# A change to a kernel

A Trainium2 kernel in raw Bass. Each change is traced through the code before it is run; then its result is given, and at the end why.

## The inputs

From the reference program:

~~~python
D_MODEL = 1024
BATCH = 1
SEQ = 512
DEPTH = 2
DEC_BATCH = 1
DEC_SEQ = 512
PAST_LEN = 128
N_META = 16
N_MIXERS = 2
N_ATTN_LAYERS = (DEPTH + 1) // 2
N_SSD_LAYERS = DEPTH // 2
EPS = 1e-6
MLA_HEADS = 16
QK_NOPE_DIM = 64
QK_ROPE_DIM = 32
QK_HEAD_DIM = QK_NOPE_DIM + QK_ROPE_DIM
V_HEAD_DIM = 64
Q_LORA_RANK = 384
KV_LORA_RANK = 256
ROPE_BASE = 10000.0
Q_BLOCK = 128
D_INNER = 2 * D_MODEL
SSD_HEAD_DIM = 64
SSD_HEADS = D_INNER // SSD_HEAD_DIM
SSD_GROUPS = 4
HEADS_PER_GROUP = SSD_HEADS // SSD_GROUPS
D_STATE = 128
D_CONV = 5
CONV_DIM = D_INNER + 2 * SSD_GROUPS * D_STATE
CHUNK = 128
META_PAD = CHUNK - N_META
FFN_HIDDEN = -(-8 * D_MODEL // (3 * 256)) * 256
kernel_name = 'hybrid_mla_ssd_encoder'
~~~

The reference program's inputs, by name, type and shape:

~~~text
x_prompt: float32 [1, 512, 1024]
x_sample: float32 [1, 512, 1024]
meta_tokens: float32 [16, 1024]
mix_norm: float32 [2, 1024]
ffn_norm: float32 [2, 1024]
mla_w_in: float32 [1, 1024, 672]
mla_q_norm: float32 [1, 384]
mla_kv_norm: float32 [1, 256]
mla_w_q_up: float32 [1, 384, 1536]
mla_w_kv_up: float32 [1, 256, 2048]
mla_q_head_norm: float32 [1, 96]
mla_k_head_norm: float32 [1, 96]
mla_w_out: float32 [1, 1024, 1024]
ssd_w_in: float32 [1, 1024, 5184]
ssd_conv_w: float32 [1, 5, 3072]
ssd_conv_b: float32 [1, 3072]
ssd_dt_bias: float32 [1, 2, 32]
ssd_a_log: float32 [1, 2, 32]
ssd_d: float32 [1, 32]
ssd_norm: float32 [1, 2048]
ssd_w_out: float32 [1, 2048, 1024]
ffn_w_gate: float32 [2, 1024, 2816]
ffn_w_up: float32 [2, 1024, 2816]
ffn_w_down: float32 [2, 2816, 1024]
final_norm: float32 [1024]
~~~

## The kernel

This version passes the check below. Parts that the changes do not touch are left out, as marked.

~~~python
import math
from contextlib import ExitStack, contextmanager
import numpy as np
import concourse.bass as bass
from concourse import mybir
F32 = mybir.dt.float32
F32R = mybir.dt.float32r
I32 = mybir.dt.int32
ALU = mybir.AluOpType
ACT = mybir.ActivationFunctionType
AX_X = mybir.AxisListType.X
AX_XY = mybir.AxisListType.XY
P = 128
D_MODEL = 1024
N_META = 16
SEQ = 512
NSEQ = 2
L = N_META + SEQ
T = NSEQ * L
# ... lines 20 to 22 left out
NB = 3
NT = T // NB
CB = NC // NB
KD = D_MODEL // P
EPS = 1e-6
HEADS, NOPE, ROPE, VD = 16, 64, 32, 64
QK = NOPE + ROPE
PAIRS = HEADS // 2
Q_RANK, KV_RANK = 384, 256
KQ, KKV = Q_RANK // P, KV_RANK // P
D_INNER, GROUPS, D_STATE, D_CONV, SHEADS, SP_ = 2048, 4, 128, 5, 32, 64
# ... lines 34 to 39 left out
F_STEP = 2
F_STEPS = F_TILES // F_STEP
BLK = 8
CK = 128
CPS = SEQ // CK
WIN = NSEQ * CPS
WINS = WIN + NSEQ
HALF = 4
# ... lines 48 to 53 left out
CW = 106
KB = 5
KW = NSEQ * KB
QHALF = L // 2
PER_HEAD = NSEQ * KB
A_SCORE, A_TURN, A_OUT, A_PREP, A_STAT = 0, 2, 4, 5, 7
TURN_DVE = 3
# ... lines 61 to 66 stand in the diff
U_FFN = F_TILES * 3
U_DT = 1
U_SSD_IN = CONV_TILES + Z_TILES
# ... lines 70 to 94 left out
C_IDENT, C_PAIR, C_UPPER, C_LOWER, C_ONES, C_STRICT_LOWER, C_STRICT_UPPER, C_MASK = (P * k for k in range(8))
B_LAST = 1
M_QE, M_QO, M_KE, M_KO, M_ROPE = range(5)
NCONST = C_MASK + 5
S_R1, S_V, S_TMP = 0, 1, 2
K_R1, K_R1SQ, K_A, K_B, K_A2, K_B2, K_RR, K_V, K_TMP, K_QS, K_KF, K_BV, K_RB = 0, 1, 2, 3, 4, 5, 6, 7, 9, 11, 13, 15, 16
INPUTS = ("x", "w", "cols", "rows", "const", "trig")
class Counts:
# ... lines 103 to 110 left out
    def want(self, sem, k=1):
        self.seen[sem.name] = self.seen.get(sem.name, 0) + k
        return self._value(0, sem)
    def ahead(self, sem, k=1):
        return self._value(0, sem) + k
    def adds(self, sem, k=1):
        self.made[sem.name] = self.made.get(sem.name, 0) + k
        return k
    def given(self, sem):
        assert self.made.get(sem.name, 0) > 0
        return self._value(1, sem)
# ... lines 122 to 136 left out
def banks(ap):
    return ap.rearrange("p (b n) -> p b n", b=NB)
def seqs(ap):
    return ap.rearrange("p (s n) -> p s n", s=NSEQ)
def key_start(w):
# ... lines 142 to 149 stand in the diff
            stats.append(("k", nxt // 2))
        stats.append(("q", nxt))
        if nxt % 4 == 0:
            prep.append(("v", nxt // 4, 0))
        prep += [("ks", nxt, s) for s in both]
# ... lines 155 to 162 left out
PREP, STATS = prep_orders()
# ... lines 164 to 166 left out
def window_start(w):
    return w // CPS * L + N_META + w % CPS * CK if w < WIN else (w - WIN) * L
def real(ap):
    return seqs(ap)[:, :, N_META:]
def encoder(nc, tensors):
    base = ExitStack()
    def sem(name):
        return base.enter_context(nc.semaphore(name))
    def sb(name, shape, dt=F32, stack=None):
        return (stack or base).enter_context(nc.sbuf_tensor(name, shape, dt))
    x_d, w_d, cols_d, rows_d, const_d, trig_d, out_d = (tensors[n] for n in INPUTS + ("out",))
# ... lines 178 to 183 left out
    Whi = [sb(f"Whi{s}", [P, BLK, P], F32R) for s in range(2)]
    Wlo = [sb(f"Wlo{s}", [P, BLK, P], F32R) for s in range(2)]
# ... lines 186 to 189 left out
    TOK = sb("TOK", [CW, 17, KW])
    SQ = sb("SQ", [P, T])
    SS = sb("SS", [P, T])
    RMS = sb("RMS", [P, T])
    RT = sb("RT", [P, 3, WINS])
    KS = sb("KS", [CW, 2, KW])
# ... lines 196 to 198 left out
    pair_sum = const[:, C_PAIR:C_PAIR + P]
    upper = const[:, C_UPPER:C_UPPER + P]
    lower = const[:, C_LOWER:C_LOWER + P]
    strict_lower = const[:, C_STRICT_LOWER:C_STRICT_LOWER + P]
    is_meta = upper[:, N_META - 1:N_META]
    one = const[:, C_ONES:C_ONES + 1]
    ones = const[:, C_ONES:C_ONES + P]
    def mask(k, n=1):
        return const[:, C_MASK + k:C_MASK + k + n]
    def col(name, k=0, n=1):
        return cols[:, COLS[name] + k:COLS[name] + k + n]
    def stat(k):
        return STAT[:, k, :]
    def tok(k, n=1):
        return TOK[:, k, :] if n == 1 else TOK[:, k:k + n, :]
    low = ExitStack()
    Uhi, Ulo = sb("Uhi", [P, KD, T], F32R, low), sb("Ulo", [P, KD, T], F32R, low)
    with ExitStack() as s:
        Chi, Clo = sb("Chi", [P, KQ + KKV, T], F32R, s), sb("Clo", [P, KQ + KKV, T], F32R, s)
        KR = [sb(f"KR{h}", [P, T], F32, s) for h in range(2)]
        with ExitStack() as s2:
            SSQ = [sb(f"SSQ{k}", [P, T], F32, s2) for k in range(2)]
            CF = [sb(f"CF{k}", [P, T], F32, s2) for k in range(2)]
        with ExitStack() as s2:
# ... lines 223 to 229 stand in the diff
    with ExitStack() as s:
        GATE, SILU, HID = (sb(n, [P, T], F32, s) for n in ("GATE", "SILU", "HID"))
# ... lines 232 to 276 left out
    LHS, X, BCH, CCH = [LHS0, LHS1], [X0, X1], [BCH0, BCH1], [CCH0, CCH1]
    SQRING = (SS, SQ, GATE, SILU)
    TA, TB = ([t[:, k * GC:(k + 1) * GC] for k in range(2)] for t in (SQ, SS))
    KX = RMS[:, 0:GC]
    with ExitStack() as s:
        QHI, QLO, KHI, KLO = ([sb(f"{n}{h}", [P, T], F32R, s) for h in range(2)] for n in ("QHI", "QLO", "KHI", "KLO"))
        V = [sb(f"V{k}", [CW, KW, 2, P], F32, s) for k in range(2)]
# ... lines 284 to 289 stand in the diff
        return ap.rearrange("p (h n) -> p h n", h=HPG)
    def heads(table, d, w, i):
# ... lines 292 to 302 left out
    def piece(b, c, width, parts=CH, at=0):
# ... lines 304 to 309 left out
    to_scalar = [sem(f"to_scalar{b}") for b in range(2)]
    grp_free = [sem(f"grp_free{b}") for b in range(2)]
    vec_steps, act_steps, pool_steps = sem("vec_steps"), sem("act_steps"), sem("pool_steps")
# ... lines 313 to 315 left out
    hi_ready, u_ready = sem("hi_ready"), sem("u_ready")
    sq_full, sq_free, sum_ready = sem("sq_full"), sem("sq_free"), sem("sum_ready")
    stat_full, row_ready = sem("stat_full"), sem("row_ready")
    scan_free = sem("scan_free")
    rms_ready = sem("rms_ready")
    trig_in, rope_sq, rope_ready = sem("trig_in"), sem("rope_sq"), sem("rope_ready")
    prep_full, prep_taken, stats_full, stats_taken = (sem(n) for n in ("prep_full", "prep_taken", "stats_full", "stats_taken"))
    q_squared, k_squared, q_turned, kr_taken = (sem(n) for n in ("q_squared", "k_squared", "q_turned", "kr_taken"))
# ... lines 324 to 334 left out
    z_full, z_taken, z_out = sem("z_full"), sem("z_taken"), [sem(f"z_out{k}") for k in range(4)]
# ... lines 336 to 343 left out
    xw_ready, s_full, dec_ready, s_taken = (sem(n) for n in ("xw_ready", "s_full", "dec_ready", "s_taken"))
    o_full, o_taken, kx_done, s2_ready = (sem(n) for n in ("o_full", "o_taken", "kx_done", "s2_ready"))
# ... lines 346 to 351 stand in the diff
    block = base.enter_context(nc.Block())
    @block.sync
    def _(sp):
# ... lines 355 to 366 left out
        def load_out(n):
            v, u = V_OUT + n, U0_SSD_OUT + n // (NSEQ * CPS) * CPS + n % CPS // 2
            sp.wait_ge(w_full[v % 2], c.want(w_full[v % 2]))
            at = n % 2 * HALF * P
# ... lines 371 to 373 left out
        def load_groups(i):
            g, s, k = i // NSEQ, i % NSEQ, i % 2
            cs, at = slice(s * CPS, (s + 1) * CPS), s * L + N_META
# ... lines 377 to 436 left out
        for group in range(GROUPS):
# ... lines 438 to 579 left out
    def _(pe):
        c = Counts()
        now = {"slot": None, "release": None}
        def mm(out, lhsT, rhs, start=True, stop=True):
            ins = pe.matmul(out, lhsT, rhs, start=start, stop=stop, skip_group_check=True)
            if now["release"] is not None:
                ins.then_inc(w_free[now["release"]], c.adds(w_free[now["release"]]))
                now["release"] = None
            return ins
# ... lines 589 to 592 left out
        def product(out, blocks, Xhi, Xlo, kts, ready=None, inside=None):
            last = len(kts) - 1
            for j, (blk, kt) in enumerate(zip(blocks, kts)):
                if ready is not None:
                    pe.wait_ge(ready, c.want(ready))
                for p, (W, X) in enumerate(((Whi, Xhi), (Whi, Xlo), (Wlo, Xhi))):
                    for n in range(NB):
                        ins = mm(out[:, n, :], W[now["slot"]][:, blk, :], X[:, kt, n * NT:(n + 1) * NT],
                                 start=(j == 0 and p == 0), stop=(j == last and p == 2))
                if inside is not None and j < last:
                    inside(j)
            return ins
        def real_product(out, blocks, Xhi, Xlo, kts, at, ready=None, inside=None):
# ... lines 606 to 641 left out
        def sums_by_part(bank, k, src, rhs, w0=0, w1=KW):
            n = rhs.shape[1]
            for w in range(w0, w1):
                ins = mm(PS[0:CW, bank, k * KW:(k + n) * KW].rearrange("p (k w) -> p k w", w=KW)[:, :, w],
                         src[:, key_start(w):key_start(w) + CW], rhs)
            return ins
# ... lines 648 to 653 left out
        def spread_rms(b):
            pe.wait_ge(row_ready, c.want(row_ready))
            pe.wait_ge(grp_free[b], c.want(grp_free[b]))
            for ch in range(NC):
                ins = mm(piece(b, ch, CH, P), STAT[0:CH, S_R1, ch:ch + 1].broadcast_to([CH, P]), ident_ch)
            ins.then_inc(to_scalar[b], c.adds(to_scalar[b]))
        pe.wait_ge(const_in, c.want(const_in, 16 * 2))
# ... lines 661 to 683 stand in the diff
                pe.wait_ge(prep_taken, n)
            k = sum(u[0] == "k" and i < n for u, i in PREP.items())
            if k:
                pe.wait_ge(kr_taken, k)
# ... lines 688 to 747 stand in the diff
                wait_stats("k", p)
            ins = sums_by_part(A_STAT, 0, SS, mask(M_KE, 2), half * KB, (half + 1) * KB)
            if half:
                ins.then_inc(stats_full, 1)
        def query_norms(x, half):
            if half == 0:
                pe.wait_ge(q_squared, NSEQ * (x + 1))
                wait_stats("q", x)
            ins = sums_by_part(A_STAT, 0, SQ, mask((M_QE, M_QO)[x % 2]), half * KB, (half + 1) * KB)
            if half:
                ins.then_inc(stats_full, 1)
        def turn_outputs(p, s):
            pe.wait_ge(o_evicted, 2 * PER_HEAD * p + PER_HEAD + KB * (s + 1))
# ... lines 761 to 764 left out
            ins.then_inc(prep_full, 1)
        def scores(t):
            x, n = divmod(t, PER_HEAD)
            if t:
                pe.wait_ge(p_full, t)
            if n == 0:
                for ready in (k_hi, k_lo, q_hi, q_lo):
                    pe.wait_ge(ready, x + 1)
            at, s = key_start(n), n // KB
            for i, (Q, K) in enumerate(((QHI, KHI), (QHI, KLO), (QLO, KHI))):
                for h in range(2):
                    ins = mm(PS[0:CW, A_SCORE + h, 0:QHALF], Q[x % 2][:, at:at + CW],
                             K[x % 2][:, s * L + h * QHALF:s * L + (h + 1) * QHALF], start=(i == 0), stop=(i == 2))
            ins.then_inc(sc_full, 1)
# ... lines 779 to 788 left out
        def outputs(t):
# ... lines 790 to 794 left out
            if t % (4 * PER_HEAD) == 0:
                pe.wait_ge(prep_taken, PREP["v", x // 4, len(V_PARTS) - 1] + 1)
            for b in range(KB):
                ins = pe.matmul(PS[0:CW, A_OUT, 0:VD], PT[t % 2][:, b, :],
                                V[x // 4 % 2][:, n // KB * KB + b, x // 2 % 2, x % 2 * VD:(x % 2 + 1) * VD],
# ... lines 800 to 818 stand in the diff
                    outputs(t - 2)
                if nxt < HEADS and n < 4:
                    if nxt % 2 == 0 and 1 <= n < 3:
                        key_norms(nxt // 2, n - 1)
                    project_q(nxt, n // 2, n % 2)
                if nxt < HEADS and nxt % 2 == 0:
# ... lines 825 to 855 left out
        def feed_forward(u0, b0, meta):
# ... lines 857 to 938 left out
            at = u0 + 2 * F_STEP + per * (F_STEPS - 2)
# ... lines 940 to 997 left out
        def cumulative_sums():
# ... lines 999 to 1002 left out
            at = (WINS + NSEQ) * SHEADS
# ... lines 1004 to 1007 left out
            mm(PS[:, 6, 0:WINS * SHEADS], lower, A[:, 1].rearrange("p w h -> p (w h)")).then_inc(tab_full, 1)
            for d in range(2):
                ins = mm(PS[:, 7, d * WIN * SHEADS:(d + 1) * WIN * SHEADS], ones,
                         A[:, d, 0:WIN, :].rearrange("p w h -> p (w h)"))
            ins.then_inc(tab_full, 1)
        def exponent_rows():
            pe.wait_ge(kt_ready, 1)
# ... lines 1015 to 1047 stand in the diff
            pe.wait_ge(rh_in[n % 2], 32 * (n // 2 + 1))
            for h in range(2):
                if n:
                    pe.wait_ge(cp_done, 2 * (n - 1) + h + 1)
                for d in range(2):
                    ins = mm(PS[:, 2 * h + d, :], LHS[i % 2][:, d, k * CK:(k + 1) * CK],
# ... lines 1054 to 1080 left out
        def out_projection(r, m):
# ... lines 1082 to 1089 left out
            for j in range(CPS):
                if m == 0 and j > 1:
                    pe.wait_ge(t_taken, CPS * r + j + 1)
                blk = j // 2 * HALF + m % 2 * 2 + j % 2
                for p, (W, Xs) in enumerate(((Whi, YThi), (Whi, YTlo), (Wlo, YThi))):
# ... lines 1095 to 1102 stand in the diff
                pe.wait_ge(g_ready, 1)
            elif q == 1:
                pe.wait_ge(s_taken, 1)
# ... lines 1106 to 1181 left out
    def _(act):
        c = Counts()
        sq_by = [None]
        def squares(src, done, dst=SQ):
            if sq_by[0] is not None:
                act.wait_ge(sq_by[0], c.want(sq_by[0]))
            act.activation(dst[:], src, ACT.Square).then_inc(sq_full, c.adds(sq_full))
# ... lines 1189 to 1195 left out
        def take_rms(b):
            act.wait_ge(to_scalar[b], c.want(to_scalar[b]))
            act.activation(banks(RMS[:]), group(b), ACT.Copy).then_inc(act_steps, c.adds(act_steps))
            act.wait_ge(act_steps, c.given(act_steps))
            act.sem_inc(grp_free[b], 1)
            act.sem_inc(rms_ready, 1)
        act.dma_start(cols[:], cols_d).then_inc(const_in, 16)
        act.dma_start(const[:], const_d).then_inc(const_in, 16)
# ... lines 1204 to 1209 stand in the diff
        gain_and_squares("mix0", lambda k: act.wait_ge(x_in[k], c.want(x_in[k], 16)))
        for m in range(KQ + KKV):
            b = m % 2
            act.wait_ge(to_scalar[b], c.want(to_scalar[b]))
            if m >= 2:
                act.wait_ge(u_ready, c.want(u_ready, KD + 1 if m == 2 else 1))
            act.activation(banks(CF[b][:]), group(b), ACT.Copy).then_inc(act_steps, c.adds(act_steps))
            act.wait_ge(act_steps, c.given(act_steps))
            act.sem_inc(grp_free[b], 1)
            gain = col("q_norm", m) if m < KQ else col("kv_norm", m - KQ)
            act.activation(Chi[:, m, :], CF[b][:], ACT.Copy, scale=gain).then_inc(hi_ready, c.adds(hi_ready))
# ... lines 1221 to 1244 stand in the diff
                act.wait_ge(k_hi, 2 * p)
            act.activation(of_seq(SS[:], s), halves, ACT.Square).then_inc(k_squared, 1)
            if p:
# ... lines 1248 to 1259 stand in the diff
            act.activation(SQ[:, s * L:(s + 1) * L], QR[:, s * L:(s + 1) * L], ACT.Square).then_inc(q_squared, 1)
        def high_q(x):
            act.wait_ge(q_turned, x + 1)
            if x >= 2:
                act.wait_ge(sc_full, (x - 1) * PER_HEAD)
            act.activation(QHI[x % 2][:], QR[:], ACT.Copy).then_inc(q_hi, 1)
        def high_k(x):
            act.wait_ge(prep_taken, PREP["ks", x, 1] + 1)
            if x >= 2:
                act.wait_ge(sc_full, (x - 1) * PER_HEAD)
            act.activation(KHI[x % 2][:], SS[:], ACT.Copy).then_inc(k_hi, 1)
# ... lines 1271 to 1295 left out
        def evict(t):
# ... lines 1297 to 1299 left out
            if w == 0 and x >= 4:
                act.wait_ge(prep_full, PREP["o", x // 2 - 2, 1] + 1)
            act.activation(O[x // 2 % 2][:, w, x % 2 * VD:(x % 2 + 1) * VD], PS[0:CW, A_OUT, 0:VD], ACT.Copy,
                           scale=SINV[:, t % RING:t % RING + 1]).then_inc(o_evicted, 1)
        def take_outputs_of(p, s):
            act.wait_ge(prep_full, PREP["o", p, s] + 1)
            whole = (KB - 1) * CW
            act.activation(H[:, p, s * L:s * L + whole], PS[:, A_PREP, 0:whole], ACT.Copy)\
                .then_inc(act_steps, c.adds(act_steps))
            act.activation(H[:, p, s * L + whole:(s + 1) * L], PS[:, A_PREP + 1, CW - (L - whole):CW], ACT.Copy)\
                .then_inc(prep_taken, 1)
        def high_out(k):
# ... lines 1312 to 1319 stand in the diff
                if nxt < HEADS:
                    if n in (2, 4):
                        take_q(nxt, n // 2 - 1)
                    if nxt % 2 == 0 and n == 0:
                        take_k(nxt // 2, 1)
# ... lines 1325 to 1452 left out
        act.wait_ge(exp_in, 2)
        act.activation(LND[:], E2[:], ACT.Ln).then_inc(exp_out, 1)
# ... lines 1455 to 1462 stand in the diff
                act.activation(ZB[n % 4][:], PS[:, w, :], ACT.Silu, scale=RT[:, 0, w:w + 1]).then_inc(z_taken, 1)
                act.wait_ge(z_taken, n + 1)
                act.dma_start(z_d[group_, w], ZB[n % 4][:]).then_inc(z_out[n % 4], 16)
# ... lines 1466 to 1475 left out
        act.activation(RWhi[:].rearrange("p (b n) -> p b n", b=2), PS[:, 6:8, :], ACT.Copy).then_inc(rows_hi, 1)
# ... lines 1477 to 1584 left out
    def _(vec):
# ... lines 1586 to 1604 left out
        def rsqrt(y, v, tmp=None):
            rsqrt_seed(y, v)
            rsqrt_rounds(y, v, tmp if tmp is not None else stat(S_TMP), 3)
# ... lines 1608 to 1624 left out
        def part_sum(bank, k, n=1):
            ap = PS[0:CW, bank, k * KW:(k + n) * KW]
            return ap if n == 1 else ap.rearrange("p (k w) -> p k w", w=KW)
        def step(ins):
            ins.then_inc(vec_steps, c.adds(vec_steps))
            vec.wait_ge(vec_steps, c.given(vec_steps))
        def rms_factor(width):
            vec.wait_ge(stat_full, c.want(stat_full))
            vec.tensor_scalar(stat(S_V), stat_sum(0), 1.0 / width, EPS, ALU.mult, ALU.add)\
                .then_inc(vec_steps, c.adds(vec_steps))
            vec.wait_ge(vec_steps, c.given(vec_steps))
            rsqrt(stat(S_R1), stat(S_V))
            vec.sem_inc(row_ready, 1)
# ... lines 1638 to 1640 left out
        for m in range(KQ + KKV):
            vec.wait_ge(hi_ready, c.want(hi_ready))
            gain = col("q_norm", m) if m < KQ else col("kv_norm", m - KQ)
# ... lines 1644 to 1700 stand in the diff
        def key_factors(p, part):
            if part == 0:
                vec.wait_ge(stats_full, STATS["k", p] + 1)
                vec.tensor_tensor(tok(K_V, 2), part_sum(A_STAT, 0, 2), pairwise(K_B2), ALU.mult).then_inc(stats_taken, 1)
                vec.wait_ge(stats_taken, STATS["k", p] + 1)
                step(vec.tensor_tensor(tok(K_V, 2), tok(K_V, 2), pairwise(K_RR), ALU.add))
                rsqrt_seed(tok(K_KF, 2), tok(K_V, 2))
                rsqrt_rounds(tok(K_KF, 2), tok(K_V, 2), tok(K_TMP, 2), 1)
                return
            rsqrt_rounds(tok(K_KF, 2), tok(K_V, 2), tok(K_TMP, 2), 2)
            if p:
                vec.wait_ge(prep_full, PREP["ks", 2 * p - 1, 1] + 1)
            vec.tensor_tensor(KS[:], tok(K_KF, 2), pairwise(K_B), ALU.mult).then_inc(ks_ready, 1)
        def query_factors(x, part):
            y = tok(K_QS + x % 2)
            if part == 0:
                vec.wait_ge(stats_full, STATS["q", x] + 1)
                vec.tensor_tensor(tok(K_V), part_sum(A_STAT, 0), tok(K_A2), ALU.mult).then_inc(stats_taken, 1)
                vec.wait_ge(stats_taken, STATS["q", x] + 1)
                step(vec.tensor_scalar(tok(K_V), tok(K_V), EPS, None, ALU.add))
                if x >= 2:
                    vec.wait_ge(p_full, (x - 1) * PER_HEAD)
                rsqrt_seed(y, tok(K_V))
                rsqrt_rounds(y, tok(K_V), tok(K_TMP), 1)
                return
            rsqrt_rounds(y, tok(K_V), tok(K_TMP), 2)
            vec.scalar_tensor_tensor(y, y, 1.0 / math.sqrt(QK), tok(K_A), ALU.mult, ALU.mult).then_inc(qs_ready, 1)
        def turn_queries(x):
# ... lines 1729 to 1741 stand in the diff
            vec.tensor_tensor(QLO[x % 2][:], QR[:], QHI[x % 2][:].bitcast(F32), ALU.subtract).then_inc(q_lo, 1)
        def low_k(x):
            vec.wait_ge(k_hi, x + 1)
            vec.tensor_tensor(KLO[x % 2][:], SS[:], KHI[x % 2][:].bitcast(F32), ALU.subtract).then_inc(k_lo, 1)
# ... lines 1746 to 1759 left out
        def take_turned(t):
# ... lines 1761 to 1763 left out
            vec.tensor_copy(PT[t % 2][:, 0:TURN_DVE, :],
                            PS[0:CW, A_TURN, 0:TURN_DVE * CW].rearrange("p (b q) -> p b q", q=CW)).then_inc(pt_vector, 1)
# ... lines 1766 to 1769 left out
            vec.reciprocal(SINV[:, t % RING:t % RING + 1], SSUM[:, t % RING:t % RING + 1]).then_inc(rinv_ready, 1)
        def low_out(k):
# ... lines 1772 to 1785 stand in the diff
                        take_k(nxt // 2, 1)
                    if n in (5, 8, 9) and nxt % 4 == 0:
                        take_v(nxt // 4, (5, 8, 9).index(n))
                    if 6 <= n < 8:
                        scale_keys(nxt, n - 6)
                elif nxt < HEADS:
# ... lines 1792 to 1831 left out
        def window_factor(sums, width, w0=0):
# ... lines 1833 to 1858 left out
        def feed_forward(b0, after, meta):
            b = [b0]
            n = T if meta else NSEQ * SEQ
            of = group if meta else real_group
# ... lines 1863 to 1944 left out
        for at, n, bank, x in ((0, WIN, 7, 0), (WIN, NSEQ, 6, 2 * SHEADS)):
# ... lines 1946 to 1951 left out
        def conv(t, g):
# ... lines 1953 to 1963 left out
            for tap in (0, 1, 3, 4):
                off = tap - mid
                to = slice(max(0, -off), L - max(0, off))
                of = slice(max(0, off), L - max(0, -off))
# ... lines 1968 to 2004 left out
        at = WINS * SHEADS
# ... lines 2006 to 2056 left out
        def take_state(i, q):
            J = JOBS * i + q
            vec.wait_ge(s_full, J + 1)
            bank = PS[:, 4 if q % 2 or q == 0 else 5, :]
# ... lines 2061 to 2222 left out
def blocks(w, kt_first=True):
# ... lines 2224 to 2233 left out
def head_order(h, v):
    nope, rope = v[..., :NOPE], v[..., NOPE:]
    parts = (nope, rope, swapped(rope)) if h % 2 == 0 else (rope, swapped(rope), nope)
# ... lines 2237 to 2252 left out
def weight_stream(a):
    w_in = a["mla_w_in"][0]
    rope = w_in[:, Q_RANK + KV_RANK:]
    rope = np.concatenate([rope, swapped(rope)] * 2, 1)
    parts = [blocks(np.concatenate([w_in[:, :Q_RANK + KV_RANK], rope], 1)).reshape(-1, P, P)]
# ... lines 2258 to 2287 left out
    parts = [by_tile(a["mix_norm"][0]), by_tile(a["ffn_norm"][0]), by_tile(a["mix_norm"][1]),
             by_tile(a["ffn_norm"][1]), by_tile(a["final_norm"]), by_tile(a["mla_q_norm"][0]),
             by_tile(a["mla_kv_norm"][0]),
             np.stack([head_order(h, a["mla_q_head_norm"][0]) for h in range(2)], 1),
             np.concatenate([k_head[:NOPE]] * 2)[:, None],
             np.concatenate([kr, swapped(kr)] * 2)[:, None],
# ... lines 2294 to 2319 left out
def kernel(**inputs):
# ... lines 2321 to 2334 left out
    tensors = {n: nc.dram_tensor("in_" + n, v.shape, mybir.dt.from_np(v.dtype), kind="ExternalInput").ap()
               for n, v in arrays.items()}
    tensors["out"] = nc.dram_tensor("out", (KD, P, T), F32, kind="ExternalOutput").ap()
# ... lines 2338 to 2341 left out
~~~

## The check

Each version is built for the chip and then run in the instruction-level simulator with its race detector on. The run must end, and the outputs must be finite and agree with the reference within bounds. A version can fail by a data race, a semaphore race, a deadlock, NaN or inf, wrong values, a read of memory that it has not written, or a refusal by the build. The simulator fills memory that was never written with NaN and refuses most reads of bytes that still belong to an earlier tile.

## Change 1, to the kernel above

~~~diff
--- before.py
+++ after.py
@@ -61,6 +61,7 @@
 RING = 4
 V_PARTS = ((0, 2), (2, 4), (4, 6), (6, KW))
 HG_LOADS = 8
+ZORDER = (5, 6, 7, 0, 1, 2, 3, 4)
 U_MLA_IN = KQ + KKV + 1
 U_PAIR = 2
 U_OUT = KD
@@ -142,8 +143,10 @@
     return w // KB * L + min(w % KB * CW, L - CW)
 def prep_orders():
     both = range(NSEQ)
-    prep, stats = [("rope", s) for s in both] + [("k", 0, s) for s in both], []
-    for j in range(-1, HEADS - 1):
+    prep = [("k", 0, s) for s in both] + [("q", 0, s) for s in both] + [("v", 0, 0)]
+    prep += [("ks", 0, s) for s in both] + [("v", 0, i) for i in range(1, len(V_PARTS))]
+    stats = [("k", 0), ("q", 0)]
+    for j in range(HEADS - 1):
         nxt = j + 1
         prep += [("q", nxt, s) for s in both]
         if nxt % 2 == 0:
@@ -223,7 +226,7 @@
             QR = sb("QR", [P, T], F32, s2)
             PR = [sb(f"PR{k}", [CW, L], F32, s2) for k in range(2)]
             PT = [sb(f"PT{k}", [CW, KB, CW], F32, s2) for k in range(2)]
-    trig_k = RMS[:, 0:L]
+    trig_k = KR[1][:, 0:L]
     trig_q = RMS[:].rearrange("p (h l) -> p h l", h=2)
     with ExitStack() as s:
         Ohi, Olo = sb("Ohi", [P, KD, T], F32R, s), sb("Olo", [P, KD, T], F32R, s)
@@ -284,6 +287,8 @@
         O = [sb(f"O{k}", [CW, KW, P], F32, s) for k in range(2)]
     PS = base.enter_context(nc.psum_tensor("PS", [P, 8, 512], F32))
     STAT_BANK = 6
+    def pair(b):
+        return PS[:, b:b + 2, 0:QHALF]
     def group(b, n=NT, parts=P, at=0):
         return PS[at:at + parts, NB * b:NB * b + NB, 0:n]
     def by_head(ap):
@@ -346,6 +351,8 @@
     y_full, y_ready, yz_done, ysq_done = (sem(n) for n in ("y_full", "y_ready", "yz_done", "ysq_done"))
     t_full, t_hi, t_taken = sem("t_full"), sem("t_hi"), sem("t_taken")
     proj_full, proj_taken, whi_ready = sem("proj_full"), sem("proj_taken"), sem("whi_ready")
+    rope_raw, pair_full, pair_taken, rope_full, rope_taken = (sem(n) for n in ("rope_raw", "pair_full", "pair_taken",
+                                                                              "rope_full", "rope_taken"))
     dt_turned, spread_full, spread_taken = sem("dt_turned"), sem("spread_full"), sem("spread_taken")
     ssd_rms, h_back = sem("ssd_rms"), [sem(f"h_back{k}") for k in range(HBACK)]
     u_half, third_full = [sem(f"u_half{s}") for s in range(NSEQ)], sem("third_full")
@@ -661,23 +668,14 @@
         for m in range(U_MLA_IN):
             enter_unit(m)
             pe.wait_ge(grp_free[m % 2], c.want(grp_free[m % 2]))
-            product(group(m % 2), range(KD), Uhi, Ulo, range(KD), u_ready if m == 0 else None)\
+            def norm_sums(kt):
+                if (m, kt) in ((KQ, 0), (KQ + 1, 0), (KQ + KKV, 4)):
+                    k = m - KQ
+                    pe.wait_ge(sum_ready, c.want(sum_ready))
+                    sums_by_part(A_STAT, k, (SS, *SSQ)[k], one).then_inc(stat_full, c.adds(stat_full))
+            product(group(m % 2), range(KD), Uhi, Ulo, range(KD), u_ready if m == 0 else None, norm_sums)\
                 .then_inc(to_scalar[m % 2], c.adds(to_scalar[m % 2]))
-        pe.wait_ge(sum_ready, c.want(sum_ready))
-        sums_by_part(STAT_BANK, 0, SS, one)
-        pe.wait_ge(sum_ready, c.want(sum_ready))
-        sums_by_part(STAT_BANK, 1, SSQ[0], one)
-        pe.wait_ge(sum_ready, c.want(sum_ready))
-        sums_by_part(STAT_BANK, 2, SSQ[1], one)
-        pe.wait_ge(rope_sq, c.want(rope_sq))
-        sums_by_part(STAT_BANK, 3, SQ, mask(M_ROPE)).then_inc(stat_full, c.adds(stat_full))
-        pe.wait_ge(rope_ready, c.want(rope_ready))
-        pe.wait_ge(grp_free[0], c.want(grp_free[0]))
-        for n in range(NB):
-            ins = mm(group(0)[:, n, :], pair_sum, CF[0][:, n * NT:(n + 1) * NT])
-        ins.then_inc(to_scalar[0], c.adds(to_scalar[0]))
         pe.wait_ge(u_ready, c.want(u_ready, KQ + KKV))
-        pe.wait_ge(row_ready, c.want(row_ready))
         def wait_prep(*use):
             n = PREP[use]
             if n:
@@ -688,60 +686,63 @@
         def wait_stats(*use):
             if STATS[use]:
                 pe.wait_ge(stats_taken, STATS[use])
-        halves = PS[:, A_PREP:A_PREP + 2, 0:QHALF]
         pieces = [[(w, lo, min(hi, key_start(w) + CW - s * L)) for w in range(KB * s, KB * (s + 1))
                    for lo, hi in ((max(key_start(w) - s * L, w % KB * CW, h * QHALF), (h + 1) * QHALF) for h in range(2))
                    if lo < min(hi, key_start(w) + CW - s * L)] for s in range(NSEQ)]
-        def project(s, blocks, kts, i0=0, i1=None):
+        def project(out, s, blocks, kts, i0=0, i1=None):
             steps = [(blk, kt, W, X) for blk, kt in zip(blocks, kts) for W, X in ((Whi, Chi), (Whi, Clo), (Wlo, Chi))]
             i1 = len(steps) if i1 is None else i1
             for i in range(i0, i1):
                 blk, kt, W, X = steps[i]
                 for h in range(2):
-                    ins = mm(halves[:, h, :], W[now["slot"]][:, blk, :], X[:, kt, s * L + h * QHALF:s * L + (h + 1) * QHALF],
+                    ins = mm(out[:, h, :], W[now["slot"]][:, blk, :], X[:, kt, s * L + h * QHALF:s * L + (h + 1) * QHALF],
                              start=(i == 0), stop=(i == len(steps) - 1))
             return ins
-        def project_k(p, s):
+        def project_k(p, s, bank=A_PREP):
             now["slot"] = unit_qk(p) % 2
             if s == 0:
                 pe.wait_ge(w_full[now["slot"]], c.want(w_full[now["slot"]]))
-            wait_prep("k", p, s)
-            project(s, range(2 * KQ, 2 * KQ + KKV), range(KQ, KQ + KKV)).then_inc(prep_full, 1)
-        def project_q(x, s, part):
+            if p:
+                wait_prep("k", p, s)
+            project(pair(bank), s, range(2 * KQ, 2 * KQ + KKV), range(KQ, KQ + KKV)).then_inc(prep_full, 1)
+        def project_q(x, s, part, bank=A_PREP):
             now["slot"] = unit_qk(x // 2) % 2
             of = range(x % 2 * KQ, x % 2 * KQ + KQ)
             if part == 0:
-                wait_prep("q", x, s)
-                project(s, of, range(KQ), 0, 5)
+                if x:
+                    wait_prep("q", x, s)
+                project(pair(bank), s, of, range(KQ), 0, 5)
                 return
-            project(s, of, range(KQ), 5).then_inc(prep_full, 1)
+            project(pair(bank), s, of, range(KQ), 5).then_inc(prep_full, 1)
             if x % 2 and s:
                 now["release"] = now["slot"]
-        def project_v(g, part):
+        def project_v(g, part, bank=A_PREP):
             s = unit_v(g) % 2
             if part == 0:
                 pe.wait_ge(w_full[s], c.want(w_full[s]))
-            wait_prep("v", g, part)
+            if g:
+                wait_prep("v", g, part)
             for w in range(*V_PARTS[part]):
                 i = w - V_PARTS[part][0]
                 for kt in range(KKV):
                     for p, (Xs, W) in enumerate(((Chi, Whi), (Chi, Wlo), (Clo, Whi))):
-                        ins = mm(PS[0:CW, A_PREP + i // 2, i % 2 * 2 * P:(i % 2 + 1) * 2 * P],
+                        ins = mm(PS[0:CW, bank + i // 2, i % 2 * 2 * P:(i % 2 + 1) * 2 * P],
                                  Xs[:, KQ + kt, key_start(w):key_start(w) + CW], W[s][:, kt:2 * KKV:KKV, :],
                                  start=(kt == 0 and p == 0), stop=(kt == KKV - 1 and p == 2))
             ins.then_inc(prep_full, 1)
             if part == len(V_PARTS) - 1:
                 now["release"] = s
-        def spread(s, factor):
+        def spread(out, s, factor):
             for w, lo, hi in pieces[s]:
                 at = key_start(w) - s * L
-                ins = mm(halves[:, lo // QHALF, lo % QHALF:lo % QHALF + hi - lo],
+                ins = mm(out[:, lo // QHALF, lo % QHALF:lo % QHALF + hi - lo],
                          factor[:, w:w + 1].broadcast_to([CW, P]), ident[0:CW, lo - at:hi - at])
-            ins.then_inc(prep_full, 1)
-        def spread_keys(x, s):
+            return ins
+        def spread_keys(x, s, bank=A_PREP):
             pe.wait_ge(ks_ready, x // 2 + 1)
-            wait_prep("ks", x, s)
-            spread(s, KS[:, x % 2, :])
+            if x:
+                wait_prep("ks", x, s)
+            spread(pair(bank), s, KS[:, x % 2, :]).then_inc(prep_full, 1)
         def key_norms(p, half):
             if half == 0:
                 pe.wait_ge(k_squared, NSEQ * (p + 1))
@@ -800,19 +801,44 @@
                                 start=(b == 0), stop=(b == KB - 1), skip_group_check=True)
             ins.then_inc(ov_full, 1)
         now["release"], now["slot"] = now["slot"], None
-        for g in range(2):
-            pe.wait_ge(grp_free[g], c.ahead(grp_free[g]))
+        pe.wait_ge(grp_free[0], c.ahead(grp_free[0]))
+        project_k(0, 0, 0)
+        pe.wait_ge(grp_free[1], c.ahead(grp_free[1]))
+        project_k(0, 1, 2)
+        pe.wait_ge(rope_sq, c.want(rope_sq))
+        sums_by_part(A_STAT, 3, SSQ[1], mask(M_ROPE)).then_inc(stat_full, c.adds(stat_full))
+        pe.wait_ge(rope_ready, c.want(rope_ready))
+        for n in range(NB):
+            ins = mm(PS[:, 4 + n, 0:NT], pair_sum, CF[0][:, n * NT:(n + 1) * NT])
+        ins.then_inc(pair_full, 1)
+        pe.wait_ge(row_ready, c.want(row_ready))
+        key_norms(0, 0)
+        key_norms(0, 1)
         for s in range(NSEQ):
-            wait_prep("rope", s)
-            spread(s, TOK[:, K_RB, :])
-        for s in range(NSEQ):
-            project_k(0, s)
-        for j in range(-1, HEADS):
+            pe.wait_ge(prep_taken, PREP["k", 0, s] + 1)
+            pe.wait_ge(kr_taken, s + 1)
+            project_q(0, s, 0, 2 * s)
+            project_q(0, s, 1, 2 * s)
+        pe.wait_ge(pair_taken, 1)
+        spread(pair(4), 0, TOK[:, K_RB, :]).then_inc(rope_full, 1)
+        pe.wait_ge(prep_taken, PREP["q", 0, 1] + 1)
+        spread(pair(2), 1, TOK[:, K_RB, :]).then_inc(rope_full, 1)
+        project_v(0, 0, 6)
+        pe.wait_ge(rope_taken, 1)
+        spread_keys(0, 0, 4)
+        spread_keys(0, 1, 0)
+        query_norms(0, 0)
+        query_norms(0, 1)
+        pe.wait_ge(rope_taken, 2)
+        project_v(0, 1, 3)
+        project_v(0, 2, 2)
+        pe.wait_ge(prep_taken, PREP["ks", 0, 0] + 1)
+        project_v(0, 3)
+        for j in range(HEADS):
             nxt = j + 1
             for n in range(PER_HEAD):
                 t = j * PER_HEAD + n
-                if t >= 0:
-                    scores(t)
+                scores(t)
                 if t >= 1:
                     turn_probs(t - 1)
                 if t >= 2:
@@ -1015,33 +1041,39 @@
             for w in range(WIN):
                 ins = pe.transpose(PS[:, 6 + w // CPS, w % CPS * CK:(w % CPS + 1) * CK], KT[:, w, :], ident)
             ins.then_inc(rows_full, 1)
+        def z_matmul(w, kk, kt):
+            t = slice(window_start(w), window_start(w) + CK)
+            for p, (Xs, W) in enumerate(((Uhi, Whi), (Uhi, Wlo), (Ulo, Whi))):
+                ins = mm(PS[:, w, :], Xs[:, kt, t],
+                         W[now["slot"]][:, kk * HALF:(kk + 1) * HALF, :].rearrange("p m n -> p (m n)"),
+                         start=(kt == 0 and p == 0), stop=(kt == KD - 1 and p == 2))
+            return ins
+        def z_taken_from(group_, bank):
+            return group_ * WIN + ZORDER.index(bank) + 1
         for group_ in range(GROUPS):
             if group_ == 2:
-                pe.wait_ge(z_taken, 2 * WIN)
+                pe.wait_ge(z_taken, z_taken_from(1, 7))
                 cumulative_sums()
             if group_ == 3:
-                pe.wait_ge(z_taken, 3 * WIN)
+                pe.wait_ge(z_taken, z_taken_from(2, 7))
                 exponent_rows()
             for q in range(KD // 2):
                 enter_unit(V_Z + group_ * TILES_PER_GROUP + q)
+                if q == KD // 2 - 1:
+                    for w in ZORDER:
+                        z_matmul(w, 0, 2 * q)
+                        z_matmul(w, 1, 2 * q + 1).then_inc(z_full, 1)
+                    continue
                 for kk in range(2):
-                    kt = 2 * q + kk
                     for w in range(WIN):
-                        if kt == 0 and group_:
-                            pe.wait_ge(z_taken, (group_ - 1) * WIN + w + 1)
+                        if q == 0 and kk == 0 and group_:
+                            pe.wait_ge(z_taken, z_taken_from(group_ - 1, w))
                             if group_ == 2 and w > 4:
                                 pe.wait_ge(tab_taken, w - 4)
                             if group_ == 3 and w > 5:
                                 pe.wait_ge(rows_taken, 1)
-                        t = slice(window_start(w), window_start(w) + CK)
-                        for p, (Xs, W) in enumerate(((Uhi, Whi), (Uhi, Wlo), (Ulo, Whi))):
-                            ins = mm(PS[:, w, :], Xs[:, kt, t],
-                                     W[now["slot"]][:, kk * HALF:(kk + 1) * HALF, :].rearrange("p m n -> p (m n)"),
-                                     start=(kt == 0 and p == 0), stop=(kt == KD - 1 and p == 2))
-                        if kt == KD - 1:
-                            ins.then_inc(z_full, 1)
+                        z_matmul(w, kk, 2 * q + kk)
         now["release"], now["slot"] = now["slot"], None
-        pe.wait_ge(z_taken, GROUPS * WIN)
         def decays(n):
             i, k = divmod(n, CPS)
             pe.wait_ge(hg_in[i % 2], 16 * HG_LOADS * (i // 2 + 1))
@@ -1095,8 +1127,11 @@
                     ins = mm(PS[:, 6 + m % 2, :], W[now["slot"]][:, blk, :], Xs[:, j, :],
                              start=(j == 0 and p == 0), stop=(j == CPS - 1 and p == 2))
             ins.then_inc(proj_full, 1)
+        pe.wait_ge(z_taken, z_taken_from(3, 5))
         products_bc(0)
+        pe.wait_ge(z_taken, z_taken_from(3, 3))
         decays(0)
+        pe.wait_ge(z_taken, z_taken_from(3, 4))
         chunk_state(0, 0, 4)
         for q in range(1, JOBS):
             if q == 2:
@@ -1204,6 +1239,8 @@
         for k in range(KD):
             act.dma_start(H[:, k, :], x_d[k]).then_inc(x_in[k], 16)
         act.dma_start(trig_k, trig_d[2]).then_inc(trig_in, 16)
+        for k in range(2):
+            act.dma_start(trig_q[:, k, :], trig_d[k]).then_inc(trig_in, 16)
         for s in (*w_free, *grp_free):
             act.sem_inc(s, 1)
         act.wait_ge(const_in, c.want(const_in, 16 * 2))
@@ -1221,24 +1258,18 @@
             squares(CF[b][:], sum_ready if m in (KQ - 1, KQ + KKV - 1) else sq_free)
         act.wait_ge(to_scalar[1], c.want(to_scalar[1]))
         act.wait_ge(u_ready, c.want(u_ready))
-        act.activation(banks(CF[1][:]), group(1), ACT.Copy).then_inc(act_steps, c.adds(act_steps))
-        act.wait_ge(act_steps, c.given(act_steps))
+        act.activation(banks(CF[1][:]), group(1), ACT.Copy).then_inc(rope_raw, 1)
+        act.wait_ge(rope_raw, 1)
         act.sem_inc(grp_free[1], 1)
         act.wait_ge(sum_ready, c.want(sum_ready))
-        act.activation(SQ[:], CF[1][:], ACT.Square).then_inc(rope_sq, c.adds(rope_sq))
-        act.wait_ge(to_scalar[0], c.want(to_scalar[0]))
-        act.activation(banks(KR[0][NOPE:P, :]), group(0, parts=P - NOPE, at=NOPE), ACT.Copy)\
-            .then_inc(act_steps, c.adds(act_steps))
-        act.activation(banks(KR[1][0:P - NOPE, :]), group(0, parts=P - NOPE), ACT.Copy)\
-            .then_inc(grp_free[0], c.adds(grp_free[0]))
+        act.wait_ge(stat_full, c.want(stat_full, 3))
+        act.activation(SSQ[1][:], CF[1][:], ACT.Square).then_inc(rope_sq, c.adds(rope_sq))
         sq_by[0] = None
-        act.wait_ge(stat_full, c.want(stat_full))
-        for k in range(2):
-            act.dma_start(trig_q[:, k, :], trig_d[k]).then_inc(trig_in, 16)
-        halves = PS[:, A_PREP:A_PREP + 2, 0:QHALF]
+        c.want(stat_full)
         def of_seq(ap, s):
             return ap[:, s * L:(s + 1) * L].rearrange("p (h n) -> p h n", h=2)
-        def take_k(p, s):
+        def take_k(p, s, bank=A_PREP):
+            halves = pair(bank)
             act.wait_ge(prep_full, PREP["k", p, s] + 1)
             if p:
                 act.wait_ge(k_lo, 2 * p)
@@ -1248,12 +1279,12 @@
                 act.wait_ge(prep_taken, PREP["ks", 2 * p - 1, 1] + 1)
             act.activation(of_seq(KR[0][0:NOPE, :], s), halves[0:NOPE], ACT.Copy, scale=col("k_nope")[0:NOPE])\
                 .then_inc(prep_taken, 1)
-        def take_q(x, s):
+        def take_q(x, s, bank=A_PREP):
             act.wait_ge(prep_full, PREP["q", x, s] + 1)
             if x:
                 act.wait_ge(q_hi, x)
                 act.wait_ge(q_lo, x)
-            act.activation(of_seq(QR[:], s), halves, ACT.Copy).then_inc(prep_taken, 1)
+            act.activation(of_seq(QR[:], s), pair(bank), ACT.Copy).then_inc(prep_taken, 1)
             act.wait_ge(prep_taken, PREP["q", x, s] + 1)
             if x:
                 act.wait_ge(stats_full, STATS["q", x - 1] + 1)
@@ -1312,8 +1343,16 @@
             act.wait_ge(prep_taken, PREP["o", k, 1] + 1)
             act.wait_ge(act_steps, c.given(act_steps))
             act.activation(Ohi[:, k, :], H[:, k, :], ACT.Copy).then_inc(hi_ready, c.adds(hi_ready))
-        take_k(0, 0)
-        for j in range(-1, HEADS):
+        for s in range(NSEQ):
+            take_k(0, s, 2 * s)
+        act.wait_ge(pair_full, 1)
+        act.activation(banks(KR[0][NOPE:P, :]), PS[NOPE:P, 4:7, 0:NT], ACT.Copy).then_inc(act_steps, c.adds(act_steps))
+        act.activation(banks(KR[1][0:P - NOPE, :]), PS[0:P - NOPE, 4:7, 0:NT], ACT.Copy).then_inc(pair_taken, 1)
+        for s in range(NSEQ):
+            take_q(0, s, 2 * s)
+        high_q(0)
+        high_k(0)
+        for j in range(HEADS):
             nxt = j + 1
             for n in range(PER_HEAD):
                 t = j * PER_HEAD + n
@@ -1455,8 +1494,8 @@
         act.wait_ge(exp_out, 3)
         act.activation(E1[:], LND[:], ACT.Exp, scale=-1.0).then_inc(exp_out, 1)
         def take_gates(group_):
-            for w in range(WIN):
-                n = group_ * WIN + w
+            for i, w in enumerate(ZORDER):
+                n = group_ * WIN + i
                 act.wait_ge(z_full, n + 1)
                 if n >= 4:
                     act.wait_ge(z_out[n % 4], 16 * (n // 4))
@@ -1644,57 +1683,58 @@
             vec.scalar_tensor_tensor(Clo[:, m, :], CF[m % 2][:], gain, Chi[:, m, :].bitcast(F32),
                                      ALU.mult, ALU.subtract).then_inc(u_ready, c.adds(u_ready))
             add_squares(SSQ[m >= KQ], m in (0, KQ), m in (KQ - 1, KQ + KKV - 1))
-        vec.wait_ge(rope_sq, c.want(rope_sq))
-        vec.wait_ge(trig_in, c.want(trig_in, 16))
+            if m == 0:
+                vec.wait_ge(trig_in, c.want(trig_in, 48))
+                for h in range(2):
+                    step(vec.tensor_scalar(trig_q[:, h, :], trig_q[:, h, :], col("q_head", h), None, ALU.mult))
+            if m == KQ - 1:
+                vec.wait_ge(stat_full, c.want(stat_full))
+                step(vec.tensor_scalar(tok(K_V), part_sum(A_STAT, 0), 1.0 / D_MODEL, EPS, ALU.mult, ALU.add))
+                rsqrt(tok(K_R1), tok(K_V), tok(K_TMP))
+                step(vec.tensor_tensor(tok(K_R1SQ), tok(K_R1), tok(K_R1), ALU.mult))
+            if m >= KQ:
+                k = m - KQ
+                rank, dst, dst2 = ((Q_RANK, K_A, K_A2), (KV_RANK, K_B, K_B2))[k]
+                vec.wait_ge(stat_full, c.want(stat_full))
+                step(vec.scalar_tensor_tensor(tok(K_V), part_sum(A_STAT, 1 + k), 1.0 / rank, tok(K_R1SQ),
+                                              ALU.mult, ALU.mult))
+                step(vec.tensor_scalar(tok(K_V), tok(K_V), EPS, None, ALU.add))
+                rsqrt(tok(dst), tok(K_V), tok(K_TMP))
+                if k:
+                    step(vec.tensor_tensor(tok(K_RB), tok(K_V), tok(dst), ALU.mult))
+                step(vec.tensor_tensor(tok(dst), tok(dst), tok(K_R1), ALU.mult))
+                step(vec.scalar_tensor_tensor(tok(dst2), tok(dst), 1.0 / QK, tok(dst), ALU.mult, ALU.mult))
+        step(vec.tensor_copy(tok(K_BV), tok(K_B)))
+        for w in range(KB - 1, KW, KB):
+            step(vec.tensor_tensor(TOK[:, K_BV, w:w + 1], TOK[:, K_B, w:w + 1], lower[0:CW, 2:3], ALU.mult))
+        vec.wait_ge(rope_raw, 1)
         vec.wait_ge(u_ready, c.given(u_ready))
         vec.scalar_tensor_tensor(seqs(CF[0][:]), seqs(CF[1][:]), col("k_rope"),
                                  trig_k.unsqueeze(1).broadcast_to([P, NSEQ, L]),
                                  ALU.mult, ALU.mult).then_inc(rope_ready, c.adds(rope_ready))
-        vec.wait_ge(stat_full, c.want(stat_full))
-        step(vec.tensor_scalar(tok(K_V), part_sum(STAT_BANK, 0), 1.0 / D_MODEL, EPS, ALU.mult, ALU.add))
-        rsqrt(tok(K_R1), tok(K_V), tok(K_TMP))
-        step(vec.tensor_tensor(tok(K_R1SQ), tok(K_R1), tok(K_R1), ALU.mult))
-        for k, (rank, dst, dst2) in enumerate(((Q_RANK, K_A, K_A2), (KV_RANK, K_B, K_B2))):
-            step(vec.scalar_tensor_tensor(tok(K_V), part_sum(STAT_BANK, 1 + k), 1.0 / rank, tok(K_R1SQ),
-                                          ALU.mult, ALU.mult))
-            step(vec.tensor_scalar(tok(K_V), tok(K_V), EPS, None, ALU.add))
-            rsqrt(tok(dst), tok(K_V), tok(K_TMP))
-            if k:
-                step(vec.tensor_tensor(tok(K_RB), tok(K_V), tok(dst), ALU.mult))
-            step(vec.tensor_tensor(tok(dst), tok(dst), tok(K_R1), ALU.mult))
-            step(vec.scalar_tensor_tensor(tok(dst2), tok(dst), 1.0 / QK, tok(dst), ALU.mult, ALU.mult))
-        step(vec.scalar_tensor_tensor(tok(K_RR), part_sum(STAT_BANK, 3), 1.0 / QK, tok(K_R1SQ), ALU.mult, ALU.mult))
-        vec.sem_inc(row_ready, 1)
-        step(vec.tensor_scalar(tok(K_RR), tok(K_RR), EPS, None, ALU.add))
-        step(vec.tensor_copy(tok(K_BV), tok(K_B)))
-        for w in range(KB - 1, KW, KB):
-            step(vec.tensor_tensor(TOK[:, K_BV, w:w + 1], TOK[:, K_B, w:w + 1], lower[0:CW, 2:3], ALU.mult))
-        vec.wait_ge(trig_in, c.want(trig_in, 32))
-        for h in range(2):
-            step(vec.tensor_scalar(trig_q[:, h, :], trig_q[:, h, :], col("q_head", h), None, ALU.mult))
-        halves = PS[:, A_PREP:A_PREP + 2, 0:QHALF]
         def of_seq(ap, s):
             return ap[:, s * L:(s + 1) * L].rearrange("p (h n) -> p h n", h=2)
         def pairwise(k):
             return tok(k).unsqueeze(1).broadcast_to([CW, 2, KW])
-        def scale_rope(s):
-            vec.wait_ge(prep_full, PREP["rope", s] + 1)
+        def scale_rope(s, bank):
+            halves = pair(bank)
+            vec.wait_ge(rope_full, s + 1)
             step(vec.tensor_tensor(of_seq(KR[0][NOPE:P, :], s), of_seq(KR[0][NOPE:P, :], s), halves[NOPE:P], ALU.mult))
             vec.tensor_tensor(of_seq(KR[1][0:NOPE, :], s), of_seq(KR[1][0:NOPE, :], s), halves[0:NOPE], ALU.mult)\
-                .then_inc(prep_taken, 1)
-        def take_k(p, s):
+                .then_inc(rope_taken, 1)
+        def take_k(p, s, bank=A_PREP):
             vec.wait_ge(k_squared, NSEQ * p + s + 1)
             if p:
                 vec.wait_ge(prep_taken, PREP["ks", 2 * p - 1, 1] + 1)
-            vec.tensor_scalar(of_seq(KR[1][NOPE:P, :], s), halves[NOPE:P], col("k_nope")[NOPE:P], None, ALU.mult)\
+            vec.tensor_scalar(of_seq(KR[1][NOPE:P, :], s), pair(bank)[NOPE:P], col("k_nope")[NOPE:P], None, ALU.mult)\
                 .then_inc(kr_taken, 1)
-        def take_v(g, part):
+        def take_v(g, part, bank=A_PREP):
             w0, w1 = V_PARTS[part]
             vec.wait_ge(prep_full, PREP["v", g, part] + 1)
             if g >= 2:
                 vec.wait_ge(ov_full, (4 * g - 4) * PER_HEAD)
             vec.tensor_tensor(V[g % 2][:, w0:w1, :, :].rearrange("p w e n -> p w (e n)"),
-                              PS[0:CW, A_PREP:A_PREP + 2, :].rearrange("p b n -> p (b n)")[:, 0:(w1 - w0) * 2 * P]
+                              PS[0:CW, bank:bank + 2, :].rearrange("p b n -> p (b n)")[:, 0:(w1 - w0) * 2 * P]
                               .rearrange("p (w n) -> p w n", n=2 * P),
                               TOK[:, K_BV, w0:w1].unsqueeze(2).broadcast_to([CW, w1 - w0, 2 * P]), ALU.mult)\
                 .then_inc(prep_taken, 1)
@@ -1729,13 +1769,13 @@
             vec.wait_ge(q_squared, NSEQ * (x + 1))
             vec.tensor_tensor(seqs(QR[:]), seqs(QR[:]), trig_q[:, x % 2, :].unsqueeze(1).broadcast_to([P, NSEQ, L]),
                               ALU.mult).then_inc(q_turned, 1)
-        def scale_keys(x, s):
+        def scale_keys(x, s, bank=A_PREP):
             vec.wait_ge(prep_full, PREP["ks", x, s] + 1)
             vec.wait_ge(stats_full, STATS["k", x // 2] + 1)
             if x:
                 vec.wait_ge(k_hi, x)
                 vec.wait_ge(k_lo, x)
-            vec.tensor_tensor(of_seq(SS[:], s), of_seq(KR[x % 2][:], s), halves, ALU.mult).then_inc(prep_taken, 1)
+            vec.tensor_tensor(of_seq(SS[:], s), of_seq(KR[x % 2][:], s), pair(bank), ALU.mult).then_inc(prep_taken, 1)
         def low_q(x):
             vec.wait_ge(q_hi, x + 1)
             vec.wait_ge(q_turned, x + 1)
@@ -1772,14 +1812,33 @@
             vec.wait_ge(hi_ready, c.want(hi_ready))
             vec.tensor_tensor(Olo[:, k, :], H[:, k, :], Ohi[:, k, :].bitcast(F32), ALU.subtract)\
                 .then_inc(o_split, c.adds(o_split))
+        vec.wait_ge(rope_ready, c.given(rope_ready))
         for s in range(NSEQ):
-            scale_rope(s)
-        take_k(0, 0)
-        for j in range(-1, HEADS):
+            take_k(0, s, 2 * s)
+        vec.wait_ge(stat_full, c.want(stat_full))
+        step(vec.scalar_tensor_tensor(tok(K_RR), part_sum(A_STAT, 3), 1.0 / QK, tok(K_R1SQ), ALU.mult, ALU.mult))
+        vec.sem_inc(row_ready, 1)
+        step(vec.tensor_scalar(tok(K_RR), tok(K_RR), EPS, None, ALU.add))
+        key_factors(0, 0)
+        key_factors(0, 1)
+        scale_rope(0, 4)
+        scale_rope(1, 2)
+        take_v(0, 0, 6)
+        turn_queries(0)
+        scale_keys(0, 0, 4)
+        scale_keys(0, 1, 0)
+        low_q(0)
+        low_k(0)
+        query_factors(0, 0)
+        take_v(0, 1, 3)
+        take_v(0, 2, 2)
+        query_factors(0, 1)
+        take_v(0, 3)
+        for j in range(HEADS):
             nxt = j + 1
             for n in range(PER_HEAD):
                 t = j * PER_HEAD + n
-                if n == 0 and j >= 0 and j % 4 == 0:
+                if n == 0 and j and j % 4 == 0:
                     take_v(j // 4, len(V_PARTS) - 1)
                 if nxt < HEADS and nxt % 2 == 0:
                     if n == 0:
~~~

### Trace

1. Hunks in order.
- ZORDER is added.
- `prep_orders` gets a new prologue order (k, q, v, ks, v), and the "rope" uses go.
- `trig_k` moves from RMS to `KR[1]`, and `pair(b)` is added.
- Semaphores rope_raw, pair_full, pair_taken, rope_full and rope_taken are added.
- PE: the norm sums move inside the unit products and write bank 7 (A_STAT) instead of bank 6, with one stat_full increment each.
- PE: the helpers get a `bank` argument, and the j=-1 trip becomes a straight prologue over banks 0..7.
- PE: z matmuls finish in ZORDER, and the final z_taken wait is split.
- ACT: trig_q loads move to the start, rope squares go to `SSQ[1]`, and there is a new prologue.
- ACT: gates are taken in ZORDER.
- DVE: statistics are taken inside the m loop, and there is a new prologue.

2. PREP numbers: k00=0, k01=1, q00=2, q01=3, v0=4, ks0=5, ks1=6, v1=7, v2=8, v3=9. PE increments prep_full in that order, since the rope spreads use rope_full. ACT makes prep_taken 1..4 and DVE makes 5..10. Could DVE's `take_v(0, 0, 6)` meet a wait meant for q01? It needs prep_full 5. That follows PE's `wait_ge(prep_taken, PREP["q", 0, 1] + 1)`, so the counts cannot mix.

3. `trig_k` in `KR[1]`: DVE reads it for rope_ready. ACT writes `KR[1]` only after pair_full, which PE raises after rope_ready. DVE's own `take_k` follows `wait_ge(rope_ready, c.given(rope_ready))`. Three loads share trig_in and the reader waits for 48, the full sum.

4. `SSQ[1]` as rope square target: ACT waits stat_full 3, so PE has read SS, `SSQ[0]` and `SSQ[1]`. PE reads the square after rope_sq. QR takes over `SSQ[0]`'s place, and its last PE reader was the k=1 sum. SS is rewritten in `take_k`, after the same stat_full 3.

5. Progress of the m loop.
- DVE m=2 waits stat_full 1, from PE m=3, kt 0. PE needs the first sum_ready and the eviction of m=1.
- DVE m=3 waits 2, from PE m=4. That needs the eviction of m=2, and ACT there wants only the m=0 u_ready.
- DVE m=4 waits 3, from PE m=5, kt 4, after DVE's own `add_squares` for m=4.

No cycle appears. ACT's wants (3, then 1) and DVE's four wants both match the four increments.

6. Bank 7 during the m loop. PE writes k=0 (columns 0:10), k=1 (10:20), k=2 (20:30) and later k=3 (30:40). DVE reads `part_sum(A_STAT, 0)` at m=2, `1 + k` at m=3 and m=4. Columns differ, but bank and partitions 0..105 are shared. What keeps the k=1 write behind the k=0 read? PE at m=4, kt 0 waits `sum_ready` 2, which DVE raises in `add_squares(SSQ[m >= KQ], ...)` at m=2. The k=0 read stands after that increment in DVE's stream. Another wait is grp_free[0] from ACT's eviction of m=2, which depends on the u_ready of m=0. Neither covers the read.

7. Next pair: the k=2 write waits sum_ready 3, raised by DVE at m=4 after the stepped k=1 read, so it is ordered. The k=3 write waits grp_free from ACT, u_ready (raised before the k=2 read) and rope_sq. ACT raises rope_sq after stat_full 3, which starts the k=2 read but does not end it. This pair is unordered too. The old code wrote all four sums before one stat_full. The Trainium skill's PSUM page says that a TensorE write and a VectorE read of one bank and quadrant collide even at disjoint columns. It asks for semaphores by bank.

8. How near in time? After stat_full 1, PE still has 63 matmuls of 352 columns in m=3, several microseconds, while DVE normally waits for the sum. Before k=3 there are 27 matmuls plus two key projections. Actual overlap is unlikely, so only a check by ordering would report it.

9. Prologue banks.
- project_k uses 0,1 after grp_free[0] and 2,3 after grp_free[1].
- The pair sum uses 4..6. Group 1 is evicted and 6 is unused.
- project_q reuses 0,1 and 2,3 after prep_taken and kr_taken.
- The rope spread on 4,5 follows pair_taken, and on 2,3 follows prep_taken 4.
- v0 writes only bank 6 (two windows, 512 columns).
- ks0 on 4,5 follows rope_taken 1. ks1 on 0,1 follows prep_taken 4.
- v1 (bank 3) and v2 (bank 2) follow rope_taken 2.
- v3 on 5,6 follows prep_taken 6.

`key_norms` overwrites bank 7 after row_ready, behind all DVE reads there. `query_norms` waits stats_taken 1.

10. Into the loop: scores(0) on banks 0,1 waits k_hi and k_lo, behind ks1's read. Turns on 2,3 need p_full, whose scale comes from `query_factors(0, 1)`, issued after take_v 1 and 2; ACT's wait for it is left out. `outputs(0)` waits prep_taken 10, and so does `wait_prep("q", 1, 0)`. DVE's `if n == 0 and j and j % 4 == 0` does not take v3 twice.

11. Z order: z_taken_from(1,7)=11 covers banks 5, 6, 7 before `cumulative_sums`. z_taken_from(3,3)=31 covers 0..3 before `decays(0)`, and z_taken_from(3,4)=32 covers 4. `products_bc` waits for bank 5 alone. Its bank is left out, as are the sync waits that load z_d. Each bank still accumulates kt 6 then 7, with stop at 7.

12. Weighing: values, counts and progress hold on the printed lines. One fault stands, met first at PE m=4, kt 0: a bank 7 write with nothing ordering it after DVE's read of the same bank, and again at k=3. It is certain as missing order though improbable as overlap in time. The forecast is a PSUM bank race, with a real chance of passing if only actual overlap or shared bytes are reported.

Verdict before the run: it fails with a data race (chance of passing: 46 in 100).

### Result

The version failed with a data race.

~~~text
PsumBankConflict: PSUM bank conflict (core 0): PE WRITE(PS) and the earlier DVE READ(PS) both use PSUM bank 7, partitions 0-31, and nothing orders them: the earlier instruction is DVE instruction #25 and engine PE is only synchronized with DVE instructions through #24.
Prior Instruction I-19029 : DVE TensorScalarPtr wait:S[stat_full]>=1 out=[dt.float32@TOK_set+70:[[170, 106], [1, 10]]] in=[dt.float32@PS_set+3584:[[4096, 106], [1, 10]], 0.0009765625, 0.000001] op0=AluOpType.mult reverse0=False op1=AluOpType.add reverse1=False apply_transpose=False is_tensor_scalar_addr=False is_scalar_tensor_tensor=False is_tensor_tensor_scan=False negate_second_output=False  update:S[vec_steps]++1
Current Instruction I-1659 :  PE Matmult wait:S[sum_ready]>=2 out=[dt.float32@PS_set+3594:[[4096, 106], [10, 1]]] in=[dt.float32@const_set+512:[[901, 128], [1, 1]], dt.float32@SSQ0_set:[[1056, 128], [1, 106]]] start_tensor_calc=True stop_tensor_calc=True tile_size=(128, 128) tile_position=(0, 0) 
~~~

## Trying a fix

Step 6 found the reported pair: DVE #25 reads k=0, and the k=1 PE Matmult waits `sum_ready` 2, raised before that read. Step 7 found the same gap at k=3. Moving the m=2 read ahead of `add_squares`, and the k=3 sums behind `rope_ready`, orders both through existing counts.

~~~diff
--- before.py
+++ after.py
@@ -806,7 +806,7 @@
         pe.wait_ge(grp_free[1], c.ahead(grp_free[1]))
         project_k(0, 1, 2)
+        pe.wait_ge(rope_ready, c.want(rope_ready))
         pe.wait_ge(rope_sq, c.want(rope_sq))
         sums_by_part(A_STAT, 3, SSQ[1], mask(M_ROPE)).then_inc(stat_full, c.adds(stat_full))
-        pe.wait_ge(rope_ready, c.want(rope_ready))
         for n in range(NB):
             ins = mm(PS[:, 4 + n, 0:NT], pair_sum, CF[0][:, n * NT:(n + 1) * NT])
@@ -1683,4 +1683,9 @@
             vec.scalar_tensor_tensor(Clo[:, m, :], CF[m % 2][:], gain, Chi[:, m, :].bitcast(F32),
                                      ALU.mult, ALU.subtract).then_inc(u_ready, c.adds(u_ready))
+            if m == KQ - 1:
+                vec.wait_ge(stat_full, c.want(stat_full))
+                step(vec.tensor_scalar(tok(K_V), part_sum(A_STAT, 0), 1.0 / D_MODEL, EPS, ALU.mult, ALU.add))
+                rsqrt(tok(K_R1), tok(K_V), tok(K_TMP))
+                step(vec.tensor_tensor(tok(K_R1SQ), tok(K_R1), tok(K_R1), ALU.mult))
             add_squares(SSQ[m >= KQ], m in (0, KQ), m in (KQ - 1, KQ + KKV - 1))
             if m == 0:
@@ -1688,9 +1693,4 @@
                 for h in range(2):
                     step(vec.tensor_scalar(trig_q[:, h, :], trig_q[:, h, :], col("q_head", h), None, ALU.mult))
-            if m == KQ - 1:
-                vec.wait_ge(stat_full, c.want(stat_full))
-                step(vec.tensor_scalar(tok(K_V), part_sum(A_STAT, 0), 1.0 / D_MODEL, EPS, ALU.mult, ALU.add))
-                rsqrt(tok(K_R1), tok(K_V), tok(K_TMP))
-                step(vec.tensor_tensor(tok(K_R1SQ), tok(K_R1), tok(K_R1), ALU.mult))
             if m >= KQ:
                 k = m - KQ
~~~

Both bank 7 writes now wait on increments that DVE makes after its stepped reads. The new waits close no cycle: `stat_full` 1 needs only the first `sum_ready` and the eviction of m=1, and `rope_ready` needs nothing from the k=3 sums. No count changes. The remaining risk is a second fault behind this one, most likely at a left-out line, such as the bank that `products_bc` writes. Chance of passing: 73 in 100.

The patched version passed the check.

The run confirms that the patched version passes; it was not run on a chip. The patch cures the fault: each rewrite of bank 7 now follows DVE's read before it. The k=3 hunk was not tested alone. It adds order: the k=1 sum now also waits for the first norm factor, and the k=3 sums also wait for `rope_ready`. "needs only" is too narrow: `enter_unit(m)` precedes that sum as well. The `products_bc` risk was a guess at left-out lines.

## Why change 1 failed

The Trainium skill's PSUM page gives the rule: two engines on one bank and quadrant need an order, even at disjoint columns. Before the change PE wrote all four sums ahead of one `stat_full` increment, so no write could follow a read of that set.

On a chip (not run), overlap could return wrong data and `PSUM_COLLISION`. A DVE running late would release PE's write and start its own read together.

The trace in hindsight. Step 6 decided it: "The k=0 read stands after that increment in DVE's stream." Step 7's second pair, the k=3 write against the k=2 read, also stood unordered in the failing code; the run stopped at the first pair, so it was not reported. The patched version orders both. The result settles the doubt in step 12: the message names missing order, and the columns are disjoint. Step 8's words "while DVE normally waits for the sum" are a guess: DVE reaches that wait only after its `add_squares` of m=2, so either may come first.

The 63 matmuls left in m=3 and the 27 before k=3 in step 8 recount, as do the z_taken counts 11, 31 and 32 in step 11. ACT's wait in step 10, and the `products_bc` bank and z_d loads in step 11, rested on left-out lines.

To carry over. When one batched PSUM hand-off is split into several writes with a read after each, check for every later write into the same bank and quadrant that a wait, direct or through a chain, holds it until the other engine's previous read has ended, even when the columns differ.
